# A change to a kernel

A Trainium2 kernel in raw Bass. Each change is traced through the code before it is run; then its result is given, and at the end why.

## The inputs

From the reference program:

~~~python
D_MODEL = 1024
BATCH = 1
SEQ = 512
DEPTH = 1
D_MIX = D_MODEL
GLA_HEADS = 4
GLA_DV = D_MIX // 2 // GLA_HEADS
GLA_DK = GLA_DV // 2
GLA_LOWRANK = 16
GLA_TAU = 16.0
GLA_CHUNK = 64
SWA_HEADS = 8
SWA_KV_HEADS = 2
SWA_HD = (D_MIX - GLA_HEADS * GLA_DV) // SWA_HEADS
SWA_WINDOW = 128
D_FF = 2816
CONV_K = 3
EPS = 1e-6
GLA_Q = GLA_HEADS * GLA_DK
GLA_K = GLA_HEADS * GLA_DK
GLA_V = GLA_HEADS * GLA_DV
GLA_R = GLA_HEADS * GLA_DV
SWA_Q = SWA_HEADS * SWA_HD
SWA_K = SWA_KV_HEADS * SWA_HD
SWA_V = SWA_KV_HEADS * SWA_HD
SPLITS = (GLA_Q, GLA_K, GLA_V, GLA_R, GLA_LOWRANK, SWA_Q, SWA_K, SWA_V)
P_IN = sum(SPLITS)
DEPTH_2 = 2
N_MIXERS = 3
HEAD_DIM = 64
BLOCK = 128
D_FF_2 = 4 * D_MODEL
A_HEADS = D_MODEL // HEAD_DIM
A_GROUPS = ((128, 1, 6), (512, 4, 5), (2048, 16, 5))
B_HEADS = D_MODEL // (2 * HEAD_DIM)
C_HEADS = D_MODEL // HEAD_DIM
C_KV_HEADS = 4
C_GROUP = C_HEADS // C_KV_HEADS
GRID_W = 64
ROPE_THETA = 10000.0
AXIS_ROPE_DIM = HEAD_DIM // 2
def setup_inputs(seed=0):
    out = dict(first_inputs(seed))
    for name, value in second_inputs(seed + 1).items():
        if name != "x":
            out[name + "_2"] = value
    return out
def setup_inputs(seed=0):
    import zlib
    import numpy as np
    out = dict(_drawn_inputs(seed))
    spreads = {}
    factors = {'mix_norm': 3.506,
     'b_alpha': 3.941,
     'gla_norm': 7.061,
     'q_norm': 8.0,
     'k_norm': 8.0,
     'sinks': 17.351,
     'ffn_norm': 4.826,
     'conv_b': 4.433,
     'norm_mix_g_2': 5.208,
     'norm_final_g_2': 8.303,
     'b_lambda_2': 4.96,
     'b_subln_g_2': 64.0,
     'norm_mlp_g_2': 8.0}
    for name, (base, spread) in spreads.items():
        noise = np.random.default_rng([zlib.crc32(name.encode()), seed]).standard_normal(out[name].shape)
        drawn = base * np.exp(spread * noise) if base else spread * noise
        out[name] = __import__('jax').numpy.asarray(drawn.astype(out[name].dtype))
    for name, factor in factors.items():
        out[name] = (out[name] * factor).astype(out[name].dtype)
    return out
~~~

## The kernel

This version passes the check below. Parts that the changes do not touch are left out, as marked.

~~~python
import math
from contextlib import ExitStack
import numpy as np
import concourse.bass as bass
from concourse import mybir
F32 = mybir.dt.float32
F32R = mybir.dt.float32r
ALU = mybir.AluOpType
ACT = mybir.ActivationFunctionType
P = 128
S = 512
D = 1024
KD = D // P
# ... lines 14 to 39 left out
NF_PLAIN = 14
# ... lines 41 to 99 left out
N_EARLY = 6
# ... lines 101 to 103 left out
FFH_BEFORE, FF_BEFORE = FFH_PREP + NF_PLAIN, FF_PREP + NF_PLAIN
# ... lines 105 to 142 left out
def program(nc, x_in, params, consts, buckets, swa_table, weights, pairs, tables, out):
    with ExitStack() as ctx:
# ... lines 145 to 162 left out
        xn_hi = sb("xn_hi", [P, KD, S], F32R)
        xn_lo = sb("xn_lo", [P, KD, S], F32R)
# ... lines 165 to 198 left out
        up_slots += [xn_hi[:, 0], xn_hi[:, 1]]
# ... lines 200 to 212 left out
        f1_hi = [(w_hi, w_lo)[f // 2 % 2][:, f // 4].rearrange("p (a k) c -> p a (k c)", a=2)[:, f % 2] for f in range(N_EARLY)]
        f1_hi += [bias_slots[:, f - N_EARLY] for f in range(N_EARLY, NF_PLAIN - 1)]
        f1_hi.append(rstd_slot[:])
        f1_lo = [arena[:, f] for f in range(N_EARLY)] + [xn_hi[:, k] for k in (0, 1, 2, 3, 4, 7)] + [xn_lo[:, k] for k in range(2)]
# ... lines 217 to 282 left out
        hi_free = sem("hi_free")
# ... lines 284 to 333 left out
        at = {"dve": 0, "act": 0}
        def link(key, eng, ins):
            at[key] += 1
            ins.then_inc(chains[key], 1)
            eng.wait_ge(chains[key], at[key])
# ... lines 339 to 544 left out
        def _(pool):
# ... lines 546 to 649 left out
            def down_low(t):
                for k in range(0, KD if t >= T_DOWN1 + KD else N_EARLY, KD // 4):
# ... lines 652 to 676 left out
            for q in range(Q_UP):
                if q == 0:
                    up_low(HI_A22, 0)
                up_low(HI_S3, q)
                if q + 1 < Q_UP:
                    up_low(HI_A11, q + 1)
                else:
                    down_split_lo(T_DOWN1)
                f_made_of(N_PLAIN + q - 1)
                if q + 1 < Q_UP:
                    for k in (HI_A12, HI_S4, HI_A22):
                        up_low(k, q + 1)
            down_split_lo(T_DOWN1 + 1)
            f_made_of(NF1 - 1)
            for t in range(T_DOWN1 + 2, T_DOWN1 + KD + 5):
                down_split_lo(t)
            pool.wait_ge(ff_ready, FF_BEFORE + fc_at(-1, N_CH - 1, 1))
            quad_lows(0, (HI_A11,))
            down_split_lo(T_DOWN1 + KD + 5)
            quad_lows(0, (HI_A12,))
            down_split_lo(T_DOWN1 + KD + 6)
            quad_lows(0, (HI_S4,))
            down_split_lo(T_DOWN1 + KD + 7)
            quad_lows(0, (HI_S3, HI_A22))
            chunk_lows(-1, N_CH - 1)
            split_lo(T_QKV[0] // 2, 0)
            split_lo(T_QKV[0] // 2, 1)
            split_los(T_QKV[0] + 2, T_MLP2[0])
            mlp2_splits(0)
            def split_t(t):
                split_lo((T_QKV[1] + t) // 2, t % 2)
            def qk_split_low(p, j):
                u = p % 2
                pool.wait_ge(qk_high, 2 * p + j + 1)
                nc.gpsimd.tensor_tensor(qk_split[:, u, j, 1], qkv[:, u, j], qk_split[:, u, j, 0].bitcast(F32),
                                        ALU.subtract).then_inc(qk_low, 1)
            def head_low(p):
                pool.wait_ge(post_hi, p + 1)
                nc.gpsimd.tensor_tensor(ff_lo[:, p], tmp[:, 0], ff_hi[:, p].bitcast(F32), ALU.subtract).then_inc(post_lo, 1)
            def head_square_low(p):
                pool.wait_ge(square_high, GH + p + 1)
                nc.gpsimd.tensor_tensor(square_split[:, 1], tmp[:, 2], square_split[:, 0].bitcast(F32),
                                        ALU.subtract).then_inc(square_low, 1)
            split_t(2)
            for p in range(PAIRS):
                split_t(3 * p + 3)
                split_t(3 * p + 4)
                if p < PAIRS - 1:
                    qk_split_low(p + 1, 0)
                if p:
                    head_square_low(p - 1)
                if p < PAIRS - 1:
                    qk_split_low(p + 1, 1)
                split_t(3 * p + 5)
                if p:
                    head_low(p - 1)
            for t in range(3 * PAIRS + 3, 3 * PAIRS + KD):
                split_t(t)
            mlp2_splits(1)
            for h in range(2):
                cols = slice((1 - h) * HS, (2 - h) * HS)
                pool.wait_ge(rstd_ready, 6 + 2 * h + 2)
                pool.wait_ge(scaled_out, KD + 2 * h)
                for k in range(OUT_DVE, KD):
                    yk = y[:, 1 - h, k]
                    nc.gpsimd.tensor_tensor(yk, yk, rstd[:, cols], ALU.mult).then_inc(final_pool, 1)
        @block.tensor
        def _(pe):
            skip = [0]
            def tile(m, p_, hi, lo, nk=KD, ready=None, late=None, inside=None):
                pe.wait_ge(hi_ready, 2 * m + p_ + 1)
                if not (isinstance(m, int) and m == 0):
                    pe.wait_ge(evac[p_], m - skip[0])
                if late is not None:
                    pe.wait_ge(late[0], late[1] - 1)
                ks = list(range(nk))
                def highs(ks, first):
                    for k in ks:
                        if ready is not None and k < ready[2]:
                            pe.wait_ge(ready[0], ready[1] + k + 1)
                        if late is not None and k == nk - 1:
                            pe.wait_ge(*late)
                        pe.matmul(G[p_][:], w_hi[:, p_, k], hi[:, k], start=(first and k == ks[0]), stop=False)
                        mm = pe.matmul(G[p_][:], w_hi[:, p_, k], lo[:, k], start=False, stop=False)
                    return mm
                def lows(ks, last):
                    for k in ks:
                        mm = pe.matmul(G[p_][:], w_lo[:, p_, k], hi[:, k], start=False, stop=(last and k == ks[-1]))
                    return mm
                if inside is not None:
                    highs(ks[:3], True)
                    norm(inside)
                    highs(ks[3:], False).then_inc(hi_free, 1)
                    pe.wait_ge(lo_ready, 2 * m + p_ + 1)
                    lows(ks, True).then_inc(tile_done, 1)
                elif ready is None and late is None:
                    highs(ks, True).then_inc(hi_free, 1)
                    pe.wait_ge(lo_ready, 2 * m + p_ + 1)
                    lows(ks, True).then_inc(tile_done, 1)
                else:
                    highs(ks[:-1], True)
                    pe.wait_ge(lo_ready, 2 * m + p_ + 1)
                    lows(ks[:-1], False)
                    highs(ks[-1:], False).then_inc(hi_free, 1)
                    lows(ks[-1:], True).then_inc(tile_done, 1)
            def part(t, hi, lo, ks, first=False, last=False):
                m, p_ = t // 2, t % 2
                if first:
                    pe.wait_ge(hi_ready, t + 1)
                    pe.wait_ge(lo_ready, t + 1)
                    pe.wait_ge(evac[p_], m - skip[0])
                for k in ks:
                    pe.matmul(G[p_][:], w_hi[:, p_, k], hi[:, k], start=(first and k == ks[0]), stop=False)
                    mm = pe.matmul(G[p_][:], w_hi[:, p_, k], lo[:, k], start=False, stop=False)
                if last:
                    mm.then_inc(hi_free, 1)
                for k in ks:
                    mm = pe.matmul(G[p_][:], w_lo[:, p_, k], hi[:, k], start=False, stop=(last and k == ks[-1]))
                if last:
                    mm.then_inc(tile_done, 1)
            def tiles(t0, t1, hi, lo, nk=KD, ready=None, n=None):
                if ready is not None:
                    tile(t0 // 2, 0, hi, lo, nk, ready)
                    if n is not None:
                        norm(n)
                    tile(t0 // 2, 1, hi, lo, nk)
                    t0 += 2
                with pe.Fori(t0 // 2, t1 // 2) as m:
                    for p_ in range(2):
                        tile(m, p_, hi, lo, nk)
            def norm(n):
                pe.wait_ge(mean_ready, 1)
                pe.wait_ge(norm_high, n + 1)
                pe.matmul(MB[:], mean_r[:], square_split[:, 0], start=True, stop=False)
                pe.wait_ge(norm_low, n + 1)
                pe.matmul(MB[:], mean_r[:], square_split[:, 1], start=False, stop=True).then_inc(ss_done, 1)
            def last_means(h):
                cols = slice((1 - h) * HS, (2 - h) * HS)
                pe.wait_ge(acc_done, KD * 7 - 2 + h + 1)
                pe.matmul(END_MEAN[h][:, 0:HS], ccol("mean_d"), acc[:, cols], start=True, stop=False)
                pe.wait_ge(sq_ready, KD * 7 - 2 + 2 * h + 2)
                pe.matmul(END_MEAN[h][:, 0:HS], ccol("mean_d"), tmp[:, 1, cols], start=False, stop=True).then_inc(ss_done, 1)
            def dense(T, t, a, b):
                E, p_ = T // 2 - skip[0], t % 2
                for i in range(a, b):
                    k = i // 2 if i < 2 * KD else i - 2 * KD
                    if i == 0:
                        pe.wait_ge(hi_ready, T + t + 1)
                        pe.wait_ge(evac[p_], E + t // 2)
                    if i == 2 * KD:
                        pe.wait_ge(lo_ready, T + t + 1)
                    mm = pe.matmul(G[p_][:], (w_hi if i < 2 * KD else w_lo)[:, p_, k],
                                   (xn_lo if i < 2 * KD and i % 2 else xn_hi)[:, k], start=(i == 0), stop=(i == 3 * KD - 1))
                    if i == 2 * KD - 1:
                        mm.then_inc(hi_free, 1)
                    if i == 3 * KD - 1:
                        mm.then_inc(tile_done, 1)
            def out_part(T, E, d, half, ks=None):
                t = T + 4 * half + d // 2
                p_, dd, k0 = t % 2, d % 2, 4 * half
                ks = list(range(k0, k0 + 4)) if ks is None else ks
                first, last = ks[0] == k0, ks[-1] == k0 + 3
# ... lines 839 to 845 left out
                if last and dd == 1:
                    mm.then_inc(hi_free, 1)
# ... lines 848 to 965 left out
            def gv_tile(j):
# ... lines 967 to 969 left out
                for kk in range(2):
# ... lines 971 to 974 left out
                    for n in range(NQ):
                        pe.matmul(gv_bank[n][:], xn_hi[:, k, blocks[n]], w, start=(k == 0), stop=False)
                    pe.wait_ge(xn_ready, k + 1)
                    for n in range(NQ):
                        mm = pe.matmul(gv_bank[n][:], xn_lo[:, k, blocks[n]], w, start=False, stop=False)
                mm.then_inc(hi_free, 1)
                pe.wait_ge(lo_ready, j + 1)
                for kk in range(2):
                    k = 2 * j + kk
                    w = w_lo[:, p_, slabs[kk]].rearrange("p k c -> p (k c)")
                    for n in range(NQ):
                        mm = pe.matmul(gv_bank[n][:], xn_hi[:, k, blocks[n]], w, start=False, stop=(k == KD - 1))
# ... lines 987 to 1081 left out
            def up_tile(i, p_):
# ... lines 1083 to 1086 left out
                for k in range(KD):
                    if i == p_ == 0:
                        pe.wait_ge(xn_ready, KD + k + 1)
                    pe.matmul(u[:], w_hi[:, p_, k], xn_hi[:, k], start=(k == 0), stop=False)
                    mm = pe.matmul(u[:], w_hi[:, p_, k], xn_lo[:, k], start=False, stop=False)
                mm.then_inc(hi_free, 1)
                pe.wait_ge(lo_ready, 2 * m + p_ + 1)
                for k in range(KD):
                    mm = pe.matmul(u[:], w_lo[:, p_, k], xn_hi[:, k], start=False, stop=(k == KD - 1))
# ... lines 1096 to 1154 left out
            def down_tile(j):
                t, d = T_DOWN1 + j, j % KD
                fs = list(range(N_EARLY) if j < KD else range(N_EARLY, NF_PLAIN))
# ... lines 1158 to 1169 left out
                mm.then_inc(hi_free, 1)
# ... lines 1171 to 1237 left out
            def layer_a():
# ... lines 1239 to 1248 left out
                    if p or n:
                        pe.wait_ge(c.maxed, 8 * p + 2 * n)
                    wide, short = (2, 3) if n else (1, 0)
                    for h, i in ((0, short), (1, wide), (0, wide), (1, short)):
                        a, b = c.ranges(p, i)
                        r = slice(64 * h, 64 * h + 64)
                        if (h, i) == (1, short):
                            pe.wait_ge(short_scored, 2 * p + n // 2 + 1)
                        pe.matmul(near_scores(h, i)[:, 0:(b - a) * P], qkv[r, p % 2, 0, i * P:(i + 1) * P],
                                  qkv[r, p % 2, 1, a * P:b * P], start=True,
                                  stop=True).then_inc(short_scored if (h, i) == (0, short) else c.scored, 1)
                def score_far(p):
                    projected(p, 1)
                    pe.wait_ge(c.maxed, 8 * p)
                    for n in range(NQ):
                        cols = slice(n * P, (n + 1) * P)
                        for h in range(2):
                            r = slice(64 * h, 64 * h + 64)
                            pe.matmul(SC[h][:, cols], qkv[r, p % 2, 0, cols], qkv[r, p % 2, 1, cols],
                                      start=True, stop=True).then_inc(c.scored, 1)
                def turn_p(p, n):
                    a, b = c.ranges(p, n)
                    pe.wait_ge(c.scaled, 8 * p + 2 * n + 2)
                    if p or n:
                        pe.wait_ge(c.copied, 8 * p + 2 * n)
                    for h in range(2):
                        for j in range(b - a):
                            mm = pe.transpose(TR[h][:, j * P:(j + 1) * P], prob[:, n % 2, h, j * P:(j + 1) * P], ccol("flip"))
                        mm.then_inc(c.turned, 1)
                def turn_far(p):
                    pe.wait_ge(c.copied, far_steps(p))
                    for h in range(2):
                        pe.wait_ge(c.scaled, far_steps(p) + h + 1)
                        for n in range(NQ):
                            mm = pe.transpose(TR[h][:, n * P:(n + 1) * P], far_prob[:, p % 2, h, n], ccol("flip"))
                        mm.then_inc(c.turned, 1)
                def turn_v(p):
                    projected(p, 2)
                    if p:
                        pe.wait_ge(c.v_ready, p)
                    if near(p):
                        if p:
                            pe.wait_ge(c.o_read, p)
                    else:
                        pe.wait_ge(c.maxed, 8 * NEAR)
                    for n in range(NQ):
                        mm = pe.transpose(value_bank(p)[:, n * P:(n + 1) * P], qkv[:, p % 2, 2, n * P:(n + 1) * P], ident)
                    mm.then_inc(c.vt_done, 1)
                def value(p):
                    pe.wait_ge(c.copied, 8 * (p + 1) if near(p) else far_steps(p + 1))
                    pe.wait_ge(c.v_ready, p + 1)
                    if p:
                        pe.wait_ge(c.o_read, p)
                    for n in range(NQ):
                        a, b = c.ranges(p, n) if near(p) else (n, n + 1)
                        cols = slice(n * P, (n + 1) * P)
                        for j in range(b - a):
                            for h in range(2):
                                r = slice(64 * h, 64 * h + 64)
                                mm = pe.matmul(OB[r, cols], v_tok[:, p % 2, 0, a + j, r], pT[:, h, j if near(p) else far_slot(p), cols], start=(j == 0),
                                               stop=(j == b - a - 1))
                    mm.then_inc(c.o_done, 1)
                def gate(i):
                    pe.wait_ge(*((gate_wide, i + 1) if i < 2 else (gate_wide_act, i - 1)))
                    pe.wait_ge(*((c.maxed, 8 * PAIRS) if i < 2 else (c.copied, far_steps(PAIRS))))
                    for n in range(NQ):
# ... lines 1315 to 1321 stand in the diff
                turn_p(0, 0)
                scores(0, 2)
                run(0, 48, 60)
                turn_p(0, 1)
                run(0, 60, 72)
                turn_p(0, 2)
                for p in range(1, NEAR):
                    scores(p, 0)
                    run(p, 0, 18)
                    turn_p(p - 1, 3)
                    turn_v(p - 1)
                    run(p, 18, 36)
                    turn_p(p, 0)
                    value(p - 1)
                    scores(p, 2)
                    run(p, 36, 54)
                    turn_p(p, 1)
                    run(p, 54, 72)
                    turn_p(p, 2)
                def far(a, b):
                    segment(T, FAR_AT, a, b)
                def out_first(d):
                    out_part(T_WO[0], E + 12, d, 0)
                far(0, 18)
                turn_p(2, 3)
                turn_v(2)
                score_far(3)
                far(18, 38)
                value(2)
                far(38, 60)
                score_far(4)
                far(60, 74)
                turn_far(3)
                far(74, 104)
                pe.wait_ge(grp_d, 4)
                pe.wait_ge(c.copied, far_steps(4))
                for n in range(NQ):
                    mm = pe.transpose(TR[0][0:1, n * P:(n + 1) * P], grp[:, 1, n, 0:1], ccol("flip"))
                mm.then_inc(grp_t, 1)
                far(104, 106)
                score_far(5)
                far(106, 116)
                pe.wait_ge(grp_row, 1)
                turn_far(4)
                far(116, 138)
                pe.wait_ge(c.copied, far_steps(5))
                for n in range(NQ):
                    mm = pe.matmul(TR[1][:, n:n + 1], near_row[:, n * P:(n + 1) * P], ident[0:1, 0:1], start=True, stop=True)
                mm.then_inc(grp_t, 1)
                far(138, 154)
                score_far(6)
                far(154, 162)
                pe.wait_ge(grp_d, 5)
                turn_far(5)
                far(162, 202)
                score_far(7)
                far(202, 208)
                turn_far(6)
                far(208, 226)
                turn_v(3)
                far(226, 236)
                value(3)
                far(236, 248)
                turn_v(4)
                far(248, 254)
                turn_far(7)
# ... lines 1388 to 1414 left out
            def layer_b():
# ... lines 1416 to 1465 left out
                tile(T // 2, 0, xn_hi, xn_lo, ready=(xn_ready, KD * 4, KD))
                tile(T // 2, 1, xn_hi, xn_lo, inside=4)
# ... lines 1468 to 1539 left out
            def mlp2(l):
                for n in range(N_CH):
                    t = T_MLP2[l] + KD * n
                    if n == 0:
                        tiles(t, t + KD, xn_hi, xn_lo, ready=(xn_ready, KD * (3 + 2 * l), KD), n=3 + 2 * l)
                    else:
                        tiles(t, t + KD, xn_hi, xn_lo)
# ... lines 1547 to 1552 left out
        def _(act):
            skip = [0]
            def split_hi(m, p_, first=False):
                act.wait_ge(stage_full[p_], 16 * (m + 1))
                if not first:
                    act.wait_ge(hi_free, 2 * m + p_ - 1)
# ... lines 1559 to 1660 left out
            def x_high(k):
# ... lines 1662 to 1664 left out
                act.activation(xn_hi[:, k], x[:, k], ACT.Copy, scale=mix_norm[:, k:k + 1]).then_inc(xh_ready, 1)
# ... lines 1666 to 1773 left out
            for d in range(KD):
# ... lines 1775 to 1777 left out
                act.activation(xn_hi[:, d], x[:, d], ACT.Copy, scale=pcol("ffn_norm", d, d + 1)).then_inc(xh_ready, 1)
# ... lines 1779 to 1839 left out
            def f_high(f):
                act.wait_ge(f_made, f + 1)
                if f < N_EARLY:
# ... lines 1843 to 1846 left out
            def down_split_hi(t):
# ... lines 1848 to 1850 left out
                else:
                    act.wait_ge(hi_free, t - 1)
# ... lines 1853 to 1876 left out
            for q in range(Q_UP):
# ... lines 1878 to 1902 left out
                if EARLY_AT <= q < EARLY_AT + N_EARLY:
# ... lines 1904 to 1941 left out
            def split_fast(l, q, j):
                for k in range(2):
                    d, n = 2 * j + k, KD * (4 + 2 * l)
                    act.wait_ge(product_added, UP_ADDED + N_PROD * (q + j) + (HI_A22 if k else HI_S4) + 1)
                    if l < 1:
                        act.activation(xn_hi[:, d], x[:, d], ACT.Copy, scale=pcol("mix2a" if l else "mix2b", d, d + 1)).then_inc(xh_ready, 1)
# ... lines 1948 to 1995 left out
            for f in range(N_EARLY, NF_PLAIN - 2):
                f_high(f)
            down_split_hi(T_DOWN1 + 2)
            for f in range(NF_PLAIN - 2, NF_PLAIN):
# ... lines 2000 to 2006 left out
            for e in range(KD):
                factor_half(-1, N_CH - 1, e, f1[NF_PLAIN + e])
# ... lines 2009 to 2016 left out
            def layer_a():
# ... lines 2018 to 2123 left out
                for d in range(KD):
# ... lines 2125 to 2127 left out
                    act.activation(xn_hi[:, d], x[:, d], ACT.Copy, scale=pcol("mlp2a", d, d + 1)).then_inc(xh_ready, 1)
                    act.activation(tmp[:, d % 2], x[:, d], ACT.Square).then_inc(sq_ready, 1)
                skip[0] -= WO_HALVES
            def layer_b():
# ... lines 2132 to 2221 left out
                for d in range(KD):
# ... lines 2223 to 2225 left out
                    act.activation(xn_hi[:, d], x[:, d], ACT.Copy, scale=pcol("mlp2b", d, d + 1)).then_inc(xh_ready, 1)
# ... lines 2227 to 2266 left out
        def _(dve):
            def low_x(i, k, n, g0):
                at_k = bass.ds(2 * i + k, 1)
                if g0 is not None:
                    dve.wait_ge(xh_ready, 2 * i + KD * n + k + 1)
                    dve.scalar_tensor_tensor(out=xn_lo[:, at_k].rearrange("p o s -> p (o s)"),
                                             in0=x[:, at_k].rearrange("p o s -> p (o s)"),
                                             scalar=par[:, bass.ds(2 * i + g0 + k, 1)],
                                             in1=xn_hi[:, at_k].rearrange("p o s -> p (o s)").bitcast(F32),
# ... lines 2276 to 2329 left out
            for k in range(KD):
# ... lines 2331 to 2334 left out
                dve.scalar_tensor_tensor(out=xn_lo[:, k], in0=x[:, k], scalar=mix_norm[:, k:k + 1],
                                         in1=xn_hi[:, k].bitcast(F32), op0=ALU.mult, op1=ALU.subtract).then_inc(xn_ready, 1)
# ... lines 2337 to 2441 left out
            def add_second(T, n, name):
                dve.memset(acc, 0.0).then_inc(acc_zero, 1)
                dve.wait_ge(acc_zero, n)
                for d in range(KD + 1):
# ... lines 2446 to 2451 left out
                    if d < KD:
                        dve.wait_ge(xh_ready, n * KD + d + 1)
                        dve.scalar_tensor_tensor(out=xn_lo[:, d], in0=x[:, d], scalar=pcol(name, d, d + 1),
                                                 in1=xn_hi[:, d].bitcast(F32), op0=ALU.mult, op1=ALU.subtract).then_inc(xn_ready, 1)
# ... lines 2456 to 2626 left out
                dve.wait_ge(product_done, N_PROD * q + UP_AT[HI_A12])
                dve.wait_ge(conv_2, 2 * (N_PLAIN + q) - 1)
                if q == Q_UP - 1:
                    dve.wait_ge(sum_made, N_SUM * Q_UP)
                dve.tensor_tensor(up_bank(N_PLAIN + q, 0)[:, 0:HS], p1_copy, R2, ALU.add).then_inc(product_added, 1)
            def c_01(q):
                dve.wait_ge(up_moved, moved_at(q, U2_COPY))
                dve.wait_ge(product_done, N_PROD * q + UP_AT[HI_S4])
                dve.tensor_tensor(up_bank(N_PLAIN + q, 0)[:, HS:S], u2_copy, R5, ALU.add).then_inc(product_added, 1)
            def c_1(q):
                u = up_bank(N_PLAIN + q, 1)
                dve.wait_ge(up_moved, moved_at(q, U3_COPY))
                dve.wait_ge(conv_2, 2 * (N_PLAIN + q))
                dve.tensor_tensor(u[:, 0:HS], u3_copy, R2, ALU.add).then_inc(product_added, 1)
                dve.tensor_tensor(u[:, HS:S], u3_copy, p5_home(q), ALU.add).then_inc(product_added, 1)
            def f_low(f):
                dve.wait_ge(ffh_ready, FFH_PREP + f + 1)
                if f >= N_EARLY:
                    dve.wait_ge(product_done, N_PROD * Q_UP)
                dve.tensor_tensor(f1_lo[f], f1[f], f1_hi[f].bitcast(F32), ALU.subtract).then_inc(ff_ready, 1)
            for i in range(N_PLAIN - 1):
                scaled(i, 0)
                if i - 1 in FACTORS_AT:
                    factor_lows(FACTORS_AT.index(i - 1))
                conv(i, 0)
                if i in FACTORS_AT:
                    factors_first(FACTORS_AT.index(i))
                scaled(i, 1)
                if i in FACTORS_AT:
                    factors_second(FACTORS_AT.index(i))
                if i < N_PLAIN - 2:
                    conv(i, 1)
            if N_PLAIN - 2 in FACTORS_AT:
                factor_lows(FACTORS_AT.index(N_PLAIN - 2))
            for k in (HI_S1, HI_S3, HI_S2, HI_S4):
                up_sum(0, k)
            scaled(N_PLAIN - 1, 0)
            up_sum_low(0, HI_S1)
            conv(N_PLAIN - 2, 1)
            conv(N_PLAIN - 1, 0)
            scaled(N_PLAIN - 1, 1)
            up_sum_low(0, HI_S2)
            for q in range(Q_UP):
                i, more = N_PLAIN + q, q + 1 < Q_UP
                if q:
                    c_1(q - 1)
                else:
                    conv(i - 1, 1)
                    c_00(0)
                if more:
                    up_sum(q + 1, HI_S1)
                    up_sum(q + 1, HI_S3)
                    up_sum(q + 1, HI_S2)
                if q == 1:
                    c_00(1)
                if q:
                    conv(i - 1, 1)
                if q > 1:
                    c_00(q)
                if more:
                    up_sum(q + 1, HI_S4)
                    up_sum_low(q + 1, HI_S1)
                    up_sum_low(q + 1, HI_S2)
                c_01(q)
                if EARLY_AT <= q < EARLY_AT + N_EARLY:
                    f_low(q - EARLY_AT)
# ... lines 2693 to 2700 stand in the diff
                if i == 0:
                    dve.wait_ge(slot_high, UP_HIGHS + N_HIGH * q + 1)
                    dve.wait_ge(quad_full[q % 2], UP_FULL[q % 2] + 32 * (q // 2 + 1))
                    if q:
                        dve.wait_ge(sum_made, UP_SUMS + N_SUM * q)
                    else:
                        dve.wait_ge(tile_done, T_DOWN1 + KD + 2)
                    ins = dve.tensor_tensor(SUM_Y[:], SUM_X[:], a22, ALU.add)
                elif i == 1:
                    if q:
                        dve.wait_ge(slot_low, UP_LOWS + 5 * (q - 1) + LO_POOL[HI_S3])
                    ins = dve.tensor_tensor(s3_sum, a11, SUM_X[:], ALU.subtract)
                elif i == 2:
                    dve.wait_ge(sum_made, UP_SUMS + N_SUM * q + SUM_AT[HI_S3])
                    ins = dve.tensor_tensor(SUM_X[:], SUM_Y[:], a11, ALU.subtract)
                else:
                    dve.wait_ge(sum_made, UP_SUMS + N_SUM * q + SUM_AT[HI_S2])
                    if q:
                        dve.wait_ge(slot_low, UP_LOWS + 5 * (q - 1) + LO_POOL[HI_S4])
                    ins = dve.tensor_tensor(s4_sum, a12, SUM_X[:], ALU.subtract)
                ins.then_inc(sum_made, 1)
            def quad_low(q, k):
                dve.wait_ge(slot_high, UP_HIGHS + N_HIGH * q + k + 2)
                dve.tensor_tensor(slot_lo[k], (SUM_Y if k == HI_S1 else SUM_X)[:], slot_hi[k].bitcast(F32),
                                  ALU.subtract).then_inc(sum_made, 1)
            def add_product(q, k):
                j, r1 = q % QUADS, R1[q % 2][:, 0:HS]
                x0, x1 = x[:, 2 * j], x[:, 2 * j + 1]
                dst, src = {HI_A11: (x0[:, 0:HS], r1), HI_S1: (x1[:, HS:S], R5), HI_A12: (x0[:, 0:HS], R2),
                            HI_S2: (x0[:, HS:S], r1), HI_S4: (x0[:, HS:S], R5),
                            HI_S3: (x1.rearrange("p (h s) -> p h s", h=2),
                                    r1.rearrange("p (o s) -> p o s", o=1).broadcast_to([P, 2, HS])),
                            HI_A22: (x1[:, 0:HS], R2)}[k]
                before = {HI_A12: HI_A11, HI_S4: HI_S2, HI_S3: HI_S1, HI_A22: HI_S3}.get(k)
                dve.wait_ge(product_done, UP_DONE + N_PROD * q + k + 1)
                if before is not None:
                    dve.wait_ge(product_added, UP_ADDED + N_PROD * q + before + 1)
                dve.tensor_tensor(dst, dst, src, ALU.add).then_inc(product_added, 1)
            def low_fast(l, j, k):
                d = 2 * j + k
                dve.wait_ge(xh_ready, KD * (4 + 2 * l) + d + 1)
                dve.scalar_tensor_tensor(out=xn_lo[:, d], in0=x[:, d], scalar=pcol("mix2a" if l else "mix2b", d, d + 1), in1=xn_hi[:, d].bitcast(F32),
                                         op0=ALU.mult, op1=ALU.subtract).then_inc(xn_ready, 1)
            def last_square(n, d):
                dve.wait_ge(sq_ready, KD * n + d + 1)
                dve.wait_ge(acc_done, KD * n + d)
                dve.tensor_tensor(acc, acc, tmp[:, d % 2], ALU.add).then_inc(acc_done, 1)
            def factor_half(l, n, e, f0, f1, between=None):
                i, u = e // 2, fc_at(l, n, e // 2)
                def f_low(i, a, b, src):
                    dve.tensor_tensor(fc_lo[:, i, a:b + 1].rearrange("p c s -> p (c s)"), src,
                                      fc_hi[:, i, a:b + 1].rearrange("p c s -> p (c s)").bitcast(F32),
                                      ALU.subtract).then_inc(ff_ready, 1)
                if e % 2 == 0:
                    dve.tensor_tensor(tmp[:, 2, 0:HS], f0[:, HS:S], f0[:, 0:HS], ALU.subtract).then_inc(u_ready, 1)
                    dve.wait_ge(ffh_ready, FFH_BEFORE + u + 1)
                    f_low(i, F_B11, F_B11, f0[:, 0:HS])
                    dve.wait_ge(ffh_ready, FFH_BEFORE + u + 2)
                    f_low(i, F_T1, F_T1, tmp[:, 2, 0:HS])
                    return
                dve.tensor_tensor(tmp[:, 2, HS:S], f1[:, HS:S], f0[:, HS:S], ALU.subtract).then_inc(u_ready, 1)
                if between is not None and e == KD - 1:
                    add_product(between, HI_A11)
                dve.tensor_tensor(tmp[:, 3, 0:HS], f1[:, HS:S], tmp[:, 2, 0:HS], ALU.subtract).then_inc(u_ready, 1)
                dve.wait_ge(u_ready, u + 3)
                dve.tensor_tensor(tmp[:, 3, HS:S], f1[:, 0:HS], tmp[:, 3, 0:HS], ALU.subtract).then_inc(u_ready, 1)
                dve.wait_ge(ffh_ready, FFH_BEFORE + u + 3)
                f_low(i, F_B21, F_B22, f1)
                if e == KD - 1:
                    dve.wait_ge(factor_made, QUADS + N_CH * l + n + 2)
                    dve.tensor_tensor(fc_lo[:, i, F_T2], flat_tmp[:, 6 * HS:7 * HS], fc_hi[:, i, F_T2].bitcast(F32),
                                      ALU.subtract).then_inc(factor_low, 1)
                    if between is not None:
                        add_product(between, HI_S1)
                    dve.wait_ge(ffh_ready, FFH_BEFORE + u + 4)
                    dve.tensor_tensor(fc_lo[:, i, F_T3:F_T4 + 1:2], outer_sums, fc_hi[:, i, F_T3:F_T4 + 1:2].bitcast(F32),
                                      ALU.subtract).then_inc(ff_ready, 1)
                else:
                    dve.wait_ge(ffh_ready, FFH_BEFORE + u + 4)
                    f_low(i, F_T3, F_T4, flat_tmp[:, 5 * HS:8 * HS])
            def first_sums(q, e):
                if e == 2:
                    for i in range(4):
                        quad_sum(q, i)
                elif e == 3:
                    quad_low(q, HI_S1)
                    quad_low(q, HI_S2)
            def chunk_adds(l, n):
                q = quad_at(l, n)
                ends = n == N_CH - 1
                for j in range(QUADS):
                    v = q + j
                    more = j < QUADS - 1
                    if v == Q_LAST:
                        break
                    if ends and j == 1:
                        dve.memset(acc, 0.0).then_inc(acc_zero, 1)
                    if j:
                        add_product(v, HI_A11)
                    if more:
                        quad_sum(v + 1, 0)
                    if j:
                        add_product(v, HI_S1)
                    if j == 0:
                        add_product(v, HI_A12)
                        add_product(v, HI_S2)
                    if more:
                        quad_sum(v + 1, 1)
                        quad_sum(v + 1, 2)
                    if j:
                        add_product(v, HI_A12)
                    if more:
                        quad_sum(v + 1, 3)
                        quad_low(v + 1, HI_S1)
                    if j:
                        add_product(v, HI_S2)
                    if ends and j and l < 1:
                        low_fast(l, j - 1, 0)
                    if more:
                        quad_low(v + 1, HI_S2)
                    add_product(v, HI_S4)
                    if ends and j and l < 1:
                        low_fast(l, j - 1, 1)
                    add_product(v, HI_S3)
                    add_product(v, HI_A22)
                if ends and l < 1:
                    for k in range(2):
                        low_fast(l, QUADS - 1, k)
                        last_square(4 + 2 * l, KD - 2 + k)
            def add_down(j):
                dve.wait_ge(tile_done, T_DOWN1 + j + 1)
# ... lines 2832 to 2837 stand in the diff
                if p_ == 0:
                    dve.wait_ge(ff_ready, FF_BEFORE + fc_at(-1, N_CH - 1, i))
                factor_half(-1, N_CH - 1, e, f1[NF_PLAIN + 2 * i], f1[NF_PLAIN + 2 * i + 1])
                add_down(KD + e)
                first_sums(0, e)
            add_product(0, HI_A11)
            add_product(0, HI_S1)
            chunk_adds(-1, N_CH - 1)
            def layer_a():
                c, T = dil, T_QKV[0]
                square_sum_low(2)
                dve.wait_ge(rstd_ready, 3)
                def project(p, j):
                    t = A_AT[p, j]
                    dve.wait_ge(tile_done, T + t + 1)
                    dst = qkv[:, p % 2, j].rearrange("p (n s) -> p n s", n=NQ)
                    order = "p (n s) -> p n s" if near(p) else "p (s n) -> p n s"
                    src, rs = G[t % 2][:].rearrange(order, n=NQ), rstd[:].rearrange(order, n=NQ)
                    if j == 0:
                        dst = dst[:, :, ::-1]
                    dve.scalar_tensor_tensor(out=dst, in0=src, scalar=(0.125 if j == 0 else 1.0), in1=rs, op0=ALU.mult,
                                             op1=ALU.mult).then_inc(evac[t % 2], 1)
                def v_copy(p):
                    dve.wait_ge(c.vt_done, p + 1)
                    dve.tensor_copy(v_tok[:, p % 2, 0], value_bank(p)[:].rearrange("p (t f) -> p t f", t=NQ)).then_inc(c.v_ready, 1)
                def o_copy(p):
                    dve.wait_ge(c.o_done, p + 1)
                    if near(p):
                        dve.tensor_copy(oT[:, p], OB[:]).then_inc(c.o_read, 1)
                    else:
                        dve.tensor_copy(oT[:, p].rearrange("p (s n) -> p n s", n=NQ),
                                        OB[:].rearrange("p (n s) -> p n s", n=NQ)).then_inc(c.o_read, 1)
                def score_max(p, s, out, scores, add):
                    dve.memset(small[:, 104 + s:105 + s], 0.0)
                    dve.tensor_tensor_reduce(out=out, in0=scores, in1=add, scale=1.0, scalar=-3e38, op0=ALU.add, op1=ALU.max,
                                             accum_out=mx[:, p % 2, s:s + 1]).then_inc(c.maxed, 1)
                def maximum(p, n):
                    u, (a, b) = p % 2, c.ranges(p, n)
                    w, off, s = (b - a) * P, (a - n + NQ - 1) * P, 2 * n
                    if n == 0:
                        dve.wait_ge(bias_in[u], 16 * (2 + p // 2 + 1))
                    if p or n >= 2:
                        dve.wait_ge(c.turned, 8 * p + 2 * n - 2)
                    dve.wait_ge(c.scored, 6 * p + 3 * (n // 2) + 3)
                    for h in range(2):
                        score_max(p, s + h, prob[:, n % 2, h, 0:w], near_scores(h, n)[:, 0:w], bias[:, u, h, off:off + w])
                    dve.wait_ge(c.maxed, 8 * p + s + 2)
                    dve.tensor_scalar(lse_nm[:, p, s:s + 2], mx[:, u, s:s + 2], -1.0, None, ALU.mult).then_inc(c.negated, 1)
                def maximum_far(p):
                    u = p % 2
                    dve.wait_ge(bias_in[u], 16 * (2 + p // 2 + 1))
                    dve.wait_ge(c.turned, far_steps(max(p - 1, NEAR)))
                    dve.wait_ge(c.scored, 6 * NEAR + 8 * (p - NEAR) + 8)
                    for n in range(NQ):
                        for h in range(2):
                            score_max(p, 2 * n + h, far_prob[:, u, h, n], SC[h][:, n * P:(n + 1) * P],
                                      bias[:, u, h, 3 * P:4 * P])
                        if n % 2:
                            s = 2 * n - 2
                            dve.wait_ge(c.maxed, 8 * p + s + 4)
                            dve.tensor_scalar(lse_nm[:, p, s:s + 4], mx[:, u, s:s + 4], -1.0, None,
                                              ALU.mult).then_inc(c.negated, 1)
                def scale(p, n):
                    u, s, (a, b) = p % 2, 2 * n, c.ranges(p, n)
                    dve.wait_ge(c.expd, 8 * p + s + 2)
                    dve.reciprocal(rc[:, u, s:s + 2], lse_sm[:, p, s:s + 2]).then_inc(c.recd, 1)
# ... lines 2904 to 3167 left out
            def add_last(name):
                r1 = R1[Q_LAST % 2][:, 0:HS]
                lo, hi = slice(0, HS), slice(HS, S)
                k, cols, src, made, before = {
                    "p1": (KD - 2, lo, r1, HI_A11, None), "p5": (KD - 1, hi, R5, HI_S1, None),
                    "u2": (KD - 2, hi, r1, HI_S2, None), "p3": (KD - 2, hi, R5, HI_S4, "u2"),
                    "u3_1": (KD - 1, hi, r1, HI_S3, "p3"), "u3_0": (KD - 1, lo, r1, HI_S3, None),
                    "p2": (KD - 2, lo, R2, HI_A12, "u3_1"), "p4": (KD - 1, lo, R2, HI_A22, "u3_0")}[name]
# ... lines 3176 to 3271 left out
def _weights(i):
# ... lines 3273 to 3284 left out
    seq.append(np.pad(down[:, :, 0:N_EARLY * P], ((0, 0), (0, 0), (0, D - N_EARLY * P))))
    seq.append(down[:, :, N_EARLY * P:NF_PLAIN * P])
# ... lines 3287 to 3296 left out
def _pairs(i):
    seq = [_tiles(i["w_up"][0].reshape(D, 2, NF1, P).transpose(0, 2, 1, 3).reshape(D, 2 * FF1))[N_UP1:]]
    for down in [i["w_down"][0][NF_PLAIN * P:], i["mlp_w_out_2"][0], i["mlp_w_out_2"][1]]:
# ... lines 3300 to 3353 left out
~~~

## The check

Each version is built for the chip and then run in the instruction-level simulator with its race detector on. The run must end, and the outputs must be finite and agree with the reference within bounds. A version can fail by a data race, a semaphore race, a deadlock, NaN or inf, wrong values, a read of memory that it has not written, or a refusal by the build. The simulator fills memory that was never written with NaN and refuses most reads of bytes that still belong to an earlier tile.

## Change 1, to the kernel above

~~~diff
--- before.py
+++ after.py
@@ -1315,7 +1315,7 @@
                         mm = pe.transpose(gate_bank[i][:, n * P:(n + 1) * P], gate_tok[i][:, n * P:(n + 1) * P], ccol("flip"))
                     mm.then_inc(gate_mm, 1)
                 tile(T // 2, 0, xn_hi, xn_lo, ready=(xn_ready, KD * 2, KD))
-                tile(T // 2, 1, xn_hi, xn_lo, inside=2)
+                tile(T // 2, 1, xn_hi, xn_lo, inside=4)
                 run(0, 0, 18)
                 scores(0, 0)
                 run(0, 18, 48)
@@ -2693,8 +2693,6 @@
                 conv(i, 0)
             c_1(Q_UP - 1)
             conv(NF1 - 1, 1)
-            for f in range(N_EARLY, NF_PLAIN):
-                f_low(f)
             def quad_sum(q, i):
                 a1, a2 = quad_in[q % 2]
                 a11, a12, a22 = a1[:, 0:S], a1[:, S:2 * S], a2[:, S:2 * S]
@@ -2832,6 +2830,9 @@
                 dve.tensor_tensor(x[:, j % KD], x[:, j % KD], G[j % 2][:], ALU.add).then_inc(evac[j % 2], 1)
             for j in range(KD):
                 add_down(j)
+                if j < KD // 2:
+                    f_low(N_EARLY + 2 * j)
+                    f_low(N_EARLY + 2 * j + 1)
             dve.wait_ge(f_made, NF1)
             for e in range(KD):
                 i, p_ = e // 2, e % 2
~~~

### Trace

1. Hunk 1 (PE, `layer_a`): the second projection tile goes from `inside=2` to `inside=4`, changing the `norm_high` and `norm_low` wait values before two matmuls into `MB`, then `ss_done`. Hunk 2 (DVE): removes the loop of `f_low(f)` for f = 6..13 after `conv(NF1 - 1, 1)`. Hunk 3 (DVE): issues `f_low(6 + 2j)` and `f_low(7 + 2j)` after `add_down(j)` for j = 0..3. It touches `f1_lo`, `f1_hi`, `ffh_ready`, `product_done`, `ff_ready`.

2. Hunk 1, values. `norm(n)` does `pe.wait_ge(norm_high, n + 1)`, a matmul, `pe.wait_ge(norm_low, n + 1)`, and a matmul with `.then_inc(ss_done, 1)`. With 2, the thresholds are 3 and 3. With 4, they are 5 and 5. Matmul operands are unchanged, so any effect lies in when PE passes.

3. Which norm is due here? `mlp2(l)` passes `n=3 + 2 * l`, giving 3 and 5, and `layer_b` passes `inside=4`. `layer_a` comes before `mlp2(0)`, and its DVE body starts with `square_sum_low(2)`. The sequence is 2 in layer A, 3 in the first MLP, 4 in layer B, 5 in the second MLP. The line in layer A now asks for layer B's values.

4. Could `norm_high` and `norm_low` already stand at 5? Their increments are in left-out lines. The printed consumers ask for 3 in layer A, 4 in `mlp2(0)`, 5 in layer B: one step per norm. DVE prepares the low part here with argument 2, the third one. The fourth needs sums of squares of the x that layer A's output projection updates: ACT's `tmp` squares with `pcol("mlp2a", ...)` sit at the end of its `layer_a`, after the attention work.

5. What must DVE do to get there? After `square_sum_low(2)` it executes `dve.wait_ge(rstd_ready, 3)`. That third rstd rests on the third mean, which `norm` produces with `ss_done`. PE, however, is inside `tile(T // 2, 1, ...)`: `highs(ks[:3], True)` is issued for k = 0, 1, 2, then `norm(inside)` stops at `norm_high >= 5`. The mean matmuls are not issued and `ss_done` does not advance.

6. Is there an alternative route past DVE's wait? `project(p, j)`, which increments `evac`, comes after `rstd_ready >= 3` on DVE. PE's own next work, `run(0, 0, 18)` and `scores(0, 0)`, follows the blocked tile. The highs for k = 3..7 and their `hi_free`, and the lows with `tile_done`, are also behind the wait. So x cannot receive layer A's output, and norms 3 and 4 cannot be prepared. PE needs value 5; value 5 needs PE's third mean. That is a cycle on every schedule.

7. Hunks 2 and 3, coverage: j = 0 gives f = 6, 7; j = 1 gives 8, 9; j = 2 gives 10, 11; j = 3 gives 12, 13. All eight run once, in the old order, so `ff_ready` totals stay the same. Each keeps its own `ffh_ready` and `product_done` waits; no wait was removed with the block.

8. Can the delay stall the first down tiles? `add_down(0)` waits `tile_done >= T_DOWN1 + 1`. `down_tile(j)` for j < 8 takes `range(N_EARLY)`, f = 0..5, whose lows were made in the `EARLY_AT` branch. Tiles from j = 8 use f = 6..13, and DVE reaches f = 13 after `add_down(3)`. ACT has `f_high` for 6..11, then `down_split_hi(T_DOWN1 + 2)` with `hi_free >= T_DOWN1 + 1`, met by down tile 0. Nothing here needs tile 8, so the order is feasible. The exact waits inside `down_tile` are left out.

9. Are the destinations still free? `f1_lo[6..11]` are `xn_hi` slices 0, 1, 2, 3, 4, 7, and `f1_lo[12..13]` are `xn_lo` slices 0, 1. The `product_done >= N_PROD * Q_UP` wait orders them after the up products. `add_down` touches x and G only, disjoint from these. The next `xn_hi` writer, `split_fast`, waits on `product_added` from quads, which DVE issues after these lows.

10. Ranking: hunk 3 shows no fault in printed lines. Hunk 1 leaves PE waiting for a norm two stages ahead, with DVE waiting on the mean that PE withholds. No values reach an output beyond that point, and the stall needs no particular timing. The forecast is a deadlock at the start of layer A.

Verdict before the run: it deadlocks (chance of passing: 2 in 100).

### Result

The version deadlocked.

~~~text
DeadlockException: Deadlock detected!
simulate(): machine quiescent with 45 timeline(s) still parked — deadlock:
  core 0 I-15700: parked on SemWait { wait: SyncWait { sync_type: semaphore, id: 122, ant_name: Some("ss_done"), wait_mode: sem_ge_imm, wait_value: Some(3), wait_reg: None }, receive_overhead_ns: 8 }
  core 0 I-1726: parked on SemWait { wait: SyncWait { sync_type: semaphore, id: 107, ant_name: Some("hi_ready"), wait_mode: sem_ge_reg, wait_value: None, wait_reg: Some("Pool_tmp_1722") }, receive_overhead_ns: 8 }
  core 0 I-19339: parked on SemWait { wait: SyncWait { sync_type: semaphore, id: 123, ant_name: Some("rstd_ready"), wait_mode: sem_ge_imm, wait_value: Some(3), wait_reg: None }, receive_overhead_ns: 7 }
  core 0 I-22393: parked on SemWait { wait: SyncWait { sync_type: semaphore, id: 108, ant_name: Some("lo_ready"), wait_mode: sem_ge_reg, wait_value: None, wait_reg: Some("SP_tmp_355") }, receive_overhead_ns: 0 }
  core 0 I-6937: parked on SemWait { wait: SyncWait { sync_type: semaphore, id: 203, ant_name: Some("norm_high"), wait_mode: sem_ge_imm, wait_value: Some(5), wait_reg: None }, receive_overhead_ns: 29 }
[cut]
~~~

## Trying a fix

Steps 3 to 6 found this fault: `norm_high` parked at 5 is PE inside layer A's `inside=4`, `ss_done` and `rstd_ready` parked at 3 are the mean it withholds. The message is cut. The repair must supply layer A's own norm index, 2.

~~~diff
--- before.py
+++ after.py
@@ -1316,5 +1316,5 @@
                     mm.then_inc(gate_mm, 1)
                 tile(T // 2, 0, xn_hi, xn_lo, ready=(xn_ready, KD * 2, KD))
-                tile(T // 2, 1, xn_hi, xn_lo, inside=4)
+                tile(T // 2, 1, xn_hi, xn_lo, inside=2)
                 run(0, 0, 18)
                 scores(0, 0)
~~~

With `inside=2` PE waits for 3 on `norm_high` and `norm_low`, which the third square sum supplies, so the mean and `rstd_ready` can follow. The moved `f_low` calls stay: all eight run once, in order, with their waits. The remaining risk is a left-out wait around `down_tile` or a left-out writer of the reused slots; the run reached layer A with the lows moved, which speaks against a stall or an early race there. Chance of passing: 93 in 100.

The patched version passed the check.

The run confirms that with layer A's own index restored the kernel ends with values inside the bounds, here with the `f_low` move kept; it was not run on a chip. The patch cures the fault and adds no order. It gives up hunk 1 entirely and keeps the move of the eight lows. The printed sibling calls need no mending.

## Why change 1 failed

The rule that decides the case: a wait needs an increment that is not itself behind that wait. It comes from the code and the message. Before the change, the literal in layer A's `tile` call matched `square_sum_low(2)` on DVE, so PE asked only for the norm due there. A chip would hang as well: the debugging page of the Trainium skill names an unsatisfiable set of semaphore waits as a usual cause.

The trace in hindsight. Steps 2 to 6 decided it, and the message bears them out; the `norm_low` threshold of 5 rests on the code alone, since PE never reaches that wait. Step 4 rested partly on left-out increments of `norm_high` and inferred the one-per-norm count from the printed consumers; the parked wait confirms that 5 was not reached. The doubt of steps 8 and 9, whether moving `f_low` between the `add_down` calls is safe, is settled for the simulator by the patched version, which keeps that move. The exact waits in `down_tile` remain unprinted.

To carry over. When a literal index that sets a semaphore threshold changes at one call, list the indices used at the sibling calls in program order, and check whether the producer of the new value sits behind an increment that the waiting engine itself still owes.
